# A change to a kernel

A Trainium2 kernel in Tile. Each change is traced through the code before it is run; then its result is given, and at the end why.

## The inputs

From the reference program:

~~~python
D_MODEL = 1024
BATCH = 1
SEQ = 512
DEPTH = 1
GRID_W = 64
CTX_LEN = 256
N_MIX_GROUPS = 4
D_GROUP = D_MODEL // N_MIX_GROUPS
D_MIX = N_MIX_GROUPS * D_GROUP
A_HEADS = 4
A_QK = 32
A_V = D_GROUP // A_HEADS
Q_BLOCK = 128
ROPE_BASE = 10000.0
B_HEADS = 4
B_DIM = D_GROUP // B_HEADS
WIN_R = 8
WIN_C = 16
POOL_SIZES = (2, 4, 8, 16)
POOL_CH = D_GROUP // len(POOL_SIZES)
HY_CH = D_GROUP
HY_ORDER = 2
HY_SHORT = 3
HY_BANDS = 16
HY_EMB = 1 + 2 * HY_BANDS
HY_HIDDEN = 64
HY_SIN_FREQ = 1.0
HY_MIN_DECAY = math.log(1e-2) / 1.5
HY_MAX_DECAY = math.log(1e-2) / 0.3
D_IN = 2 * A_HEADS * 2 * A_QK + A_HEADS * A_V + 3 * B_HEADS * B_DIM + D_GROUP + (HY_ORDER + 1) * HY_CH
N_EXPERTS = 16
N_EXPERT_GROUPS = 4
TOPK_GROUPS = 1
TOP_K = 2
D_EXPERT = 512
EPS = 1e-6
kernel_name = 'hybrid_diffusion_parallel_heads_moe'
F32 = jnp.float32
_drawn_inputs = setup_inputs
def setup_inputs(seed: int = 0) -> dict:
    key = jax.random.key(seed)
    ks = iter(jax.random.split(key, 40))
    def nrm(shape, s):
        return s * jax.random.normal(next(ks), shape, F32)
    return {
        'x': nrm((BATCH, SEQ, D_MODEL), 1.0),
        'c': nrm((BATCH, D_MODEL), 1.0),
        'ctx': nrm((BATCH, CTX_LEN, D_MODEL), 1.0),
        'c_ctx': nrm((D_MODEL,), 1.0),
        'norm1_g': 1.0 + nrm((DEPTH, D_MODEL), 0.1),
        'norm2_g': 1.0 + nrm((DEPTH, D_MODEL), 0.1),
        'ada_w': nrm((DEPTH, D_MODEL, 6 * D_MODEL), 0.5 * D_MODEL ** -0.5),
        'ada_b': nrm((DEPTH, 6 * D_MODEL), 0.02),
        'w_in': nrm((DEPTH, D_MODEL, D_IN), D_MODEL ** -0.5),
        'w_out': nrm((DEPTH, D_MIX, D_MODEL), D_MIX ** -0.5),
        'a_lambda': nrm((DEPTH, 4, A_QK), 0.1),
        'a_subln_g': 1.0 + nrm((DEPTH, A_V), 0.1),
        'b_rpb': nrm((DEPTH, B_HEADS, 2 * WIN_R - 1, 2 * WIN_C - 1), 0.1),
        'pool_w': nrm((DEPTH, len(POOL_SIZES), POOL_CH, POOL_CH), POOL_CH ** -0.5),
        'pool_scale': 1.0 + nrm((DEPTH, D_GROUP), 0.1),
        'hy_short_w': nrm((DEPTH, HY_SHORT, (HY_ORDER + 1) * HY_CH), 0.5),
        'hy_short_b': nrm((DEPTH, (HY_ORDER + 1) * HY_CH), 0.02),
        'hy_f_w1': nrm((DEPTH, HY_EMB, HY_HIDDEN), HY_EMB ** -0.5),
        'hy_f_b1': nrm((DEPTH, HY_HIDDEN), 0.1),
        'hy_f_w2': nrm((DEPTH, HY_HIDDEN, HY_HIDDEN), HY_HIDDEN ** -0.5),
        'hy_f_b2': nrm((DEPTH, HY_HIDDEN), 0.1),
        'hy_f_w3': nrm((DEPTH, HY_HIDDEN, HY_ORDER * 2 * HY_CH), HY_HIDDEN ** -0.5),
        'hy_f_b3': nrm((DEPTH, HY_ORDER * 2 * HY_CH), 0.1),
        'hy_skip': nrm((DEPTH, HY_ORDER, HY_CH), 0.5),
        'router_w': nrm((D_MODEL, N_EXPERTS), D_MODEL ** -0.5),
        'router_b': nrm((N_EXPERTS,), 0.01),
        'moe_w1': nrm((DEPTH, N_EXPERTS, D_MODEL, D_EXPERT), D_MODEL ** -0.5),
        'moe_w3': nrm((DEPTH, N_EXPERTS, D_MODEL, D_EXPERT), D_MODEL ** -0.5),
        'moe_w2': nrm((DEPTH, N_EXPERTS, D_EXPERT, D_MODEL), D_EXPERT ** -0.5),
        'final_g': 1.0 + nrm((D_MODEL,), 0.1),
    }
def setup_inputs(seed=0):
    import zlib
    import numpy as np
    out = dict(_drawn_inputs(seed))
    spreads = {}
    factors = {'a_lambda': 8.0, 'b_rpb': 32.416, 'a_subln_g': 3.203, 'pool_scale': 3.227}
    for name, (base, spread) in spreads.items():
        noise = np.random.default_rng([zlib.crc32(name.encode()), seed]).standard_normal(out[name].shape)
        drawn = base * np.exp(spread * noise) if base else spread * noise
        out[name] = jnp.asarray(drawn.astype(out[name].dtype))
    for name, factor in factors.items():
        out[name] = (out[name] * factor).astype(out[name].dtype)
    return out
~~~

## The kernel

This version passes the check below. Parts that the changes do not touch are left out, as marked.

~~~python
import math
from contextlib import ExitStack
import concourse.bass as bass
import concourse.tile as tile
from concourse import mybir
from concourse._compat import with_exitstack
F32 = mybir.dt.float32
F32R = mybir.dt.float32r
I32 = mybir.dt.int32
AF = mybir.ActivationFunctionType
ALU = mybir.AluOpType
AX = mybir.AxisListType
PSUM = bass.MemoryType.PSUM
DRAM = bass.MemoryType.DRAM
S = 512
# ... lines 16 to 30 left out
C_ID, C_ROT, C_BONE, C_ONES, C_LT = 0, 128, 256, 384, 512
# ... lines 32 to 41 left out
def tile_hybrid_block(ctx, tc, ins, out):
    nc = tc.nc
    V, A, G, T, SY = nc.vector, nc.scalar, nc.gpsimd, nc.tensor, nc.sync
# ... lines 45 to 50 left out
    def classes(pool, *sizes):
        def get(shape, dt, name, bufs=None):
            n = 4 * math.prod(shape[1:])
            for size, cnt in sizes:
                if n <= size:
                    return pool.tile(shape, dt, tag=f"c{size}", name=name, bufs=cnt)
            raise ValueError(name)
        return get
# ... lines 59 to 64 left out
        T.matmul(ps, a[0], b[0], start=start, stop=False)
        T.matmul(ps, a[0], b[1], start=False, stop=False)
        T.matmul(ps, a[1], b[0], start=False, stop=stop)
# ... lines 68 to 73 left out
    dr = ctx.enter_context(tc.tile_pool(name="dr", bufs=1, space=DRAM))
    NRAW, NWH = 2, 2
    class Weights:
        def __init__(self, srcs, ahead=2, tags=("raw",)):
            self.srcs, self.ahead, self.tags = srcs, ahead, tags
            self.raw, self.hi, self.ld, self.n = {}, {}, {}, 0
        def load(self, upto):
            for i in range(len(self.raw), min(upto, len(self.srcs))):
# ... lines 82 to 84 left out
                self.ld[i] = SY.dma_start(t, self.srcs[i][0])
                self.raw[i] = t
        def split(self, upto):
            for i in range(len(self.hi), min(upto, len(self.srcs))):
                self.load(i + 1)
                if not self.srcs[i][1]:
# ... lines 91 to 94 left out
                if len(self.srcs[i]) > 2:
                    self.srcs[i][2](self.raw[i])
                split(hi, lo, self.raw[i], self.srcs[i][1])
                self.hi[i] = [hi, lo]
        def next(self):
            self.n += 1
            return self.get(self.n - 1)
        def get(self, i):
            self.load(i + 1 + self.ahead)
            self.split(i + 1)
            if self.hi[i] is None:
                return self.raw[i]
            return self.hi[i]
    def behind(ins, first, sync=True):
        kind = mybir.DependencyClass.Sync if sync else mybir.DependencyClass.NoSync
        tc.add_manual_dep(ins.ins, first.ins.name, mybir.DependencyInfo(kind, mybir.DependencyReason.DATA),
# ... lines 111 to 127 left out
    SY.dma_start(cvec, ins["cc"])
    ca = cst.tile([128, NC_A], F32, name="ca")
    SY.dma_start(ca, ins["ca"])
    ident = ca[:, C_ID:C_ID + 128]
    rotp = ca[:, C_ROT:C_ROT + 128]
    bone = ca[:, C_BONE:C_BONE + 128]
    ones = ca[:, C_ONES:C_ONES + 128]
# ... lines 135 to 139 left out
    vec = cst.tile([128, ins["vec"].shape[1]], F32, name="vec")
    SY.dma_start(vec, ins["vec"])
# ... lines 142 to 147 left out
    G.dma_start(w1s, ins["hw1"])
    w2s = cst.tile([64, 66], F32, name="w2s")
    G.dma_start(w2s, ins["hw2"])
    epsb = cst.tile([128, 1], F32, name="epsb")
    V.memset(epsb, EPS)
    xd, cd = ins["x"], ins["ctx"]
# ... lines 154 to 161 left out
    rowd = dr.tile([4, 1024], F32, name="rowd")
# ... lines 163 to 166 left out
    def xbank(name, shape=(128, 512)):
        return psx.tile(list(shape), F32, tag="x", name=name, bufs=2)
    def jbank(name, shape=(128, 512)):
        return psx.tile(list(shape), F32, tag="j", name=name, bufs=2)
    def tbank(name, shape=(128, 512)):
        return pst.tile(list(shape), F32, tag="t", name=name, bufs=4)
    W1 = Weights([(ins["ada1"][c], None) for c in range(8)], ahead=5, tags=("raw", "wh", "wl"))
    htp, htp_s = open_pool("htp", "right")
    def hslot(i, shape, name):
        return htp.tile(shape, F32R, tag=f"h{i}", name=name, bufs=1)
# ... lines 177 to 179 left out
        A.activation(dst, ssq, AF.Sqrt, scale=1.0 / n, bias=epsb)
        V.reciprocal(dst, dst)
    def load_x(src, nt, first=None):
        xs = []
        for j in range(nt):
            t = t1.tile([128, 1024], F32, tag="xin", name="xin", bufs=6)
            d = SY.dma_start(t, src[j * 128:(j + 1) * 128, :])
            if first is not None:
                behind(d, first, False)
            xs.append(t)
# ... lines 190 to 203 left out
    SY.dma_start(zt, ins["zt"])
    w3s = fw([65, 1024], F32, "w3s")
    SY.dma_start(w3s, ins["hw3"])
    dec = fw([128, 4, 256], F32, "dec")
    SY.dma_start(dec, ins["dec"])
# ... lines 209 to 212 left out
    SY.dma_start(skp, ins["skip"].partition_broadcast(128))
    dftf = [[dftp.tile([128, 2, 4, 128], F32R, name=f"fwd{ft}{q}") for q in range(2)] for ft in range(2)]
    def sine(dst, p, bias):
        u = fw([64, 512], F32, "su")
        k = fw([64, 512], F32, "sk")
        V.tensor_scalar(u, p, bias, None, op0=ALU.add)
        V.tensor_scalar(k, u, TWO_PI_INV, MAGIC, op0=ALU.mult, op1=ALU.add)
        V.tensor_scalar(k, k, MAGIC, None, op0=ALU.subtract)
        V.scalar_tensor_tensor(u, k, -PI_A, u, op0=ALU.mult, op1=ALU.add)
        V.scalar_tensor_tensor(u, k, -PI_B, u, op0=ALU.mult, op1=ALU.add)
        V.scalar_tensor_tensor(u, k, -PI_C, u, op0=ALU.mult, op1=ALU.add)
        V.tensor_scalar(u, u, PI_MAX, -PI_MAX, op0=ALU.min, op1=ALU.max)
        A.activation(dst, u, AF.Sin)
    def filters():
        p = xbank("f1", (64, 512))
        T.matmul(p, w1s, zt, start=True, stop=True)
# ... lines 229 to 232 left out
        p = xbank("f2", (64, 512))
# ... lines 234 to 238 left out
        for n in range(2):
            hh = fw([128, 4, 2, 256], F32, "hh")
            sqs = fw([128, 2, 256], F32, "sqs")
            for j in range(4):
                p = xbank("f3")
                T.matmul(p, h2[:, j * 128:(j + 1) * 128], w3s[:, n * 512:(n + 1) * 512], start=True, stop=True)
                V.tensor_tensor(hh[:, j], p.rearrange("p (a c) -> p a c", a=2),
                                dec[:, j, None, :].to_broadcast([128, 2, 256]), op=ALU.mult)
# ... lines 247 to 250 left out
                if n == 0 and j in (1, 2):
                    for q in range(2):
                        behind(G.dma_start(dftf[j - 1][q], ins["dftf"][:, j - 1, q]), W1.ld[LD_D])
# ... lines 254 to 261 left out
            ss = xbank("ss", (128, 256))
            for dd in range(2):
                T.matmul(ss, ones, sqs[:, dd, :], start=(dd == 0), stop=(dd == 1))
# ... lines 265 to 268 left out
            for ft in range(2):
                fwd = dftf[ft]
                pk = []
                for m in range(4):
                    p = xbank("fk", (128, 256))
                    for st in range(2):
                        j = (m % 2) * 2 + st
                        mm3(p, [w[:, st, m, :] for w in fwd], [w[:, j] for w in hsp["s" if m < 2 else "d"]],
                            st == 0, st == 1)
                    if m % 2 == 0:
                        t2 = fw([128, 2, 256], F32, "fk")
                        pk.append(t2)
                    V.tensor_tensor(t2[:, m % 2], p, rn, op=ALU.mult)
                    if m == 0:
                        V.scalar_tensor_tensor(t2[:, 0], skp[:, n], 1.0 / 512.0, t2[:, 0], op0=ALU.mult, op1=ALU.add)
                    yield m % 2
                k = fw([128, 4, 256], F32, "kt")
                G.tensor_add(k[:, 0, :], pk[0][:, 0], pk[0][:, 1])
                G.tensor_add(k[:, 1, :], pk[1][:, 0], pk[1][:, 1])
                G.tensor_sub(k[:, 2, :], pk[0][:, 0], pk[0][:, 1])
                G.tensor_sub(k[:, 3, :], pk[1][:, 1], pk[1][:, 0])
# ... lines 290 to 295 stand in the diff
    sel = cst.tile([34, 2], F32, name="sel")
    V.memset(sel, 0.0)
    for q in (0, 32):
        V.tensor_copy(sel[q:q + 2], ident[q:q + 2, q:q + 2])
    adr = [t1.tile([34, 256], F32, name=f"adr{i}") for i in range(2)]
    for t in adr:
        V.memset(t, 0.0)
    def ada1():
        for c in range(8):
            wv = W1.next().rearrange("p (k n) -> p k n", k=8)
            p = jbank("ad", (34, 256))
            for k in range(8):
                q = k % 2 * 32
                T.matmul(p[q:q + 2], sl[:, k, :], wv[:, k, :], start=(k < 2), stop=(k >= 6))
# ... lines 310 to 315 left out
        V.tensor_tensor(md, pm, adab[:, :, None].to_broadcast([128, 16, 2]), op=ALU.add)
        V.tensor_scalar_add(m1, md[:, 8:16, :], 1.0)
        V.tensor_tensor(m1, m1, n1g[:, :, None].to_broadcast([128, 8, 2]), op=ALU.mult)
    def modulate(xs, vi):
        nt = len(xs)
        n = nt * 128
        for k in range(8):
            p = tbank("xt")
            for j in range(nt):
                T.transpose(p[:, j * 128:(j + 1) * 128], xs[j][:, k * 128:(k + 1) * 128], ident)
# ... lines 326 to 331 left out
            V.tensor_scalar(hf[:, :n], p[:, :n], m1[:, k, vi:vi + 1], md[:, k, vi:vi + 1], op0=ALU.mult, op1=ALU.add)
# ... lines 333 to 336 left out
        for _ in range(n):
            next(g, None)
    some(flt, 3)
    norm_x(xs_l)
    ad1 = ada1()
    some(ad1, 4)
    some(flt, 5)
    run(ad1)
    hT = [[hslot(q * 2 + i, [128, 4, 512], f"ht{q}{i}") for i in range(2)] for q in range(2)]
    hC = [hslot(4 + q, [128, 8, 256], f"hc{q}") for q in range(2)]
    xs_c = load_x(cd, 2, W1.ld[7])
    run(modulate(xs_l, 0))
    norm_x(xs_c)
# ... lines 350 to 393 stand in the diff
            t = t.rearrange("p (k n) -> p k n", k=4)
            g = gb["g1"][:, None, half * 512:(half + 1) * 512].to_broadcast([128, 4, 512])
# ... lines 396 to 402 stand in the diff
    def flush():
        while fins:
            ada_fin(*fins.pop())
    def mid(g, get):
        k = GS.index(g) + 1
# ... lines 408 to 419 stand in the diff
        return [t.rearrange("p (k n) -> p k n", k=8) for t in w]
    def proj_T(g, with_ctx, use, get=None):
        w = proj_w(g)
        for m in range(2):
            pl = jbank("pl")
            for k in range(8):
                mm3(pl, [t[:, k, m * 128:(m + 1) * 128] for t in w], [hT[q][k // 4][:, k % 4, :] for q in range(2)],
                    k == 0, k == 7)
                if k % 2 == 1:
                    yield
            pc = None
            if with_ctx:
                pc = jbank("pc", (128, 256))
# ... lines 433 to 437 left out
            if m == 0:
                mid(g, get)
            use(m, pl, pc)
    def proj_N(g, use, get):
        w = proj_w(g)
        for j in range(6):
            p = jbank("pn", (128, 256))
# ... lines 445 to 450 left out
            if j == 2:
                mid(g, get)
            use(j, p)
    mixt, put = {}, []
    def put_mix(get, kt_, src):
# ... lines 456 to 459 left out
        put.append(kt_)
        t = get([128, 2, 512], F32R, "mx")
        split(t[:, 0], t[:, 1], src)
        SY.dma_start(mixd[kt_ // 2, :, :, kt_ % 2, :], f(t[:]))
# ... lines 464 to 474 left out
    def use_aqk(dst, rope, scale=1.0):
        def use(m, pl, pc):
# ... lines 477 to 480 left out
            t = pw([128, 512], F32, "at")
# ... lines 482 to 490 left out
            for i in range(2):
                SY.dma_start(dst[i, m * 128:(m + 1) * 128, :], f(qs[:, i, :n]))
        return use
    def put_v(dst, get):
        def use(j, p):
            t = get([128, 256], F32, "bvs")
            (A.copy if j % 2 else V.tensor_copy)(t, p)
            SY.dma_start(dst[j * 128:(j + 1) * 128, :], t)
        return use
    def projA():
        rope = pw([128, 2, 512], F32, "rope")
        G.dma_start(rope, ins["rope"])
# ... lines 503 to 515 left out
    def short_conv(u, g, m, pl):
# ... lines 517 to 519 left out
        A.activation(u, hb, AF.Identity, scale=shw[:, 6 + ct:7 + ct], bias=shb[:, ct:ct + 1])
        V.scalar_tensor_tensor(u[:, 1:512], hb[:, 0:511], shw[:, ct:ct + 1], u[:, 1:512], op0=ALU.mult, op1=ALU.add)
        V.scalar_tensor_tensor(u[:, 0:511], hb[:, 1:512], shw[:, 12 + ct:13 + ct], u[:, 0:511], op0=ALU.mult,
                               op1=ALU.add)
    def tr_time(u):
        p = sbank("ut")
        uu = u.rearrange("p (s q) -> p s q", q=2)
        for j in range(4):
            T.transpose(p[:, j * 128:(j + 1) * 128], uu[:, (j % 2) * 128:(j % 2) * 128 + 128, j // 2], ident)
# ... lines 529 to 542 left out
    for par in range(2):
        for q in range(2):
            G.dma_start(dfti[par][q], ins["dfti"][:, par, q])
    def spectra(n, src, ys, n0, n1):
        for ft in range(2):
            fwd = dftf[ft]
            K = hw([128, 4, 256], F32, "kt")
            SY.dma_start(K, kspec[n, ft])
            bank = xbank if ft == 0 else sbank
            pe, po = bank("pe"), bank("po")
            for par, pp in ((0, pe), (1, po)):
                for cs in range(2):
                    for st in range(2):
                        mm3(pp[:, cs * 256:(cs + 1) * 256],
                            [w[:, st, cs * 2 + par, :] for w in fwd],
# ... lines 558 to 585 left out
            ys.append(y)
            if ft == 1:
                yield n1 - n1 // 2
    def hyconv():
# ... lines 590 to 592 left out
        for par in range(2):
            p = xbank("pz")
            gi = dfti[par]
            for st in range(2):
                for ft in range(2):
                    for cs in range(2):
                        mm3(p[:, st * 256:(st + 1) * 256],
                            [gi[q][:, ft, cs, st * 128:(st + 1) * 128] for q in range(2)],
                            [ys[ft][:, q, par * 2 + cs, :] for q in range(2)],
                            ft == 0 and cs == 0, ft == 1 and cs == 1)
# ... lines 603 to 608 left out
        for m in range(2):
            p = xbank("py")
            for par in range(2):
                for ft in range(2):
                    for cs in range(2):
                        mm3(p[:, par * 256:(par + 1) * 256],
                            [ys[ft][:, q, par * 2 + cs, m * 128:(m + 1) * 128] for q in range(2)],
                            [dfti[par][q][:, ft, cs, :] for q in range(2)],
                            ft == 0 and cs == 0, ft == 1 and cs == 1)
            o = hw([128, 512], F32, "mo")
            for par in range(2):
                V.tensor_tensor(o.rearrange("p (c q r) -> p q r c", q=2, r=8)[:, par],
                                p[:, par * 256:(par + 1) * 256].rearrange("p (r c) -> p r c", r=8),
                                x2c[:, m, :].rearrange("p (r c q) -> p q r c", r=8, q=2)[:, par], op=ALU.mult)
# ... lines 623 to 637 left out
    SY.dma_start(gb["g1"], rowd[0].partition_broadcast(128))
# ... lines 639 to 643 left out
    def attnA():
        avs = aw([128, 6, 256], F32, "av")
        SY.dma_start(avs, avd.rearrange("(j p) c -> p j c", p=128))
        tiles = [(h, qt) for h in range(4) for qt in range(4)]
        qk, ss, st = {}, {}, {}
        def load(h):
            qs = aw([96, 2, 512], F32R, "qst")
            ks = aw([96, 2, 768], F32R, "kst")
            for cmp in range(2):
                r0 = h * 64 + cmp * 32
                for i, (qi, ki) in enumerate(((0, 0), (1, 0), (0, 1))):
                    SY.dma_start(f(qs[i * 32:(i + 1) * 32, cmp, :]), qd[qi, r0:r0 + 32, :])
                    SY.dma_start(f(ks[i * 32:(i + 1) * 32, cmp, :]), kd[ki, r0:r0 + 32, :])
# ... lines 657 to 664 left out
        def av(h, qp, aT):
            po = xbank("poA", (128, 256))
# ... lines 667 to 670 left out
        def soft(ti, h, qt):
# ... lines 672 to 675 left out
            for cmp in range(2):
                s = ss.pop((h, qt, cmp))
# ... lines 678 to 680 left out
                if ti + 1 < 16:
                    scores(*tiles[ti + 1], cmp)
# ... lines 683 to 688 left out
            V.scalar_tensor_tensor(a, e[:, 1, :], l[:, 1:2], a, op0=ALU.mult, op1=ALU.add)
            prob[h, qt] = a
            yield 1
        def outp(h, qt):
            a = prob.pop((h, qt))
# ... lines 694 to 699 left out
            for g in range(2):
                n = 4 if g == 0 else 2
                p = xbank("tA", (128, n * 128))
                for i in range(n):
                    c = g * 4 + i
                    T.transpose(p[:, i * 128:(i + 1) * 128], a[:, c * 128:(c + 1) * 128], ident)
# ... lines 706 to 712 left out
            if qt == 3 and h % 2 == 1:
# ... lines 714 to 717 left out
                p = xbank("msA")
# ... lines 719 to 722 left out
                V.tensor_scalar(o2, o2, sub_g, 0.8, op0=ALU.mult, op1=ALU.mult)
# ... lines 724 to 729 left out
        for ti, (h, qt) in enumerate(tiles):
            yield from soft(ti, h, qt)
            if ti >= LAG:
                yield from outp(*tiles[ti - LAG])
        for ti in range(16 - LAG, 16):
            yield from outp(*tiles[ti])
# ... lines 736 to 749 left out
        A.activation(q, pl, AF.Copy, scale=-0.125)
# ... lines 751 to 754 left out
    G.dma_start(icn, ins["icnt"])
    pwt = cst.tile([128, 2, 128], F32, name="pwt")
    G.dma_start(pwt, ins["poolw"])
    late = []
    def use_pool(m, pl, pc):
# ... lines 760 to 770 left out
            G.tensor_add(s4[64:128, 2:527], s2[64:128, 1:526], s2[64:128, 3:528])
            G.tensor_mul(sm[64:128], s4[64:128, PAD:PAD + 512], icn[64:128, 0, :])
        else:
            G.tensor_add(s4[:, 2:527], s2[:, 1:526], s2[:, 3:528])
            G.tensor_add(s2[:, 4:525], s4[:, 2:523], s4[:, 6:527])
            G.tensor_mul(sm[0:64], s2[0:64, PAD:PAD + 512], icn[0:64, 1, :])
            G.tensor_add(s4[64:128, 8:520], s2[64:128, 4:516], s2[64:128, 12:524])
            G.tensor_mul(sm[64:128], s4[64:128, PAD:PAD + 512], icn[64:128, 1, :])
        G.tensor_sub(sm, sm, ub[:, PAD:PAD + 512])
        def fin():
            p = jbank("pp")
            T.matmul(p, pwt[:, m, :], sm, start=True, stop=True)
            o = pw([128, 512], F32, "po")
            A.activation(o.rearrange("p (c r) -> p r c", r=8), p.rearrange("p (r c) -> p r c", r=8), AF.Copy,
# ... lines 785 to 794 stand in the diff
        for i, _ in enumerate(proj_N(5, put_v(bvd, pw), pw)):
            if i in (2, 3):
                late.pop(0)()
            yield
# ... lines 799 to 805 stand in the diff
        pw_s.close()
        htp_s.close()
        rel["rt"], _s = open_pool("rt", "right")
        ctx.enter_context(_s)
        rel["r2"], rel["r2_s"] = open_pool("r2", "right")
        for g in range(2):
            mixt[g] = rel["r2"].tile([128, 2, 2, 512], F32R, tag="r2", name=f"mix{g}", bufs=2)
        for kt_ in put:
            if kt_ < 4:
                G.dma_start(f(mixt[kt_ // 2][:, :, kt_ % 2]), mixd[kt_ // 2, :, :, kt_ % 2])
        bp_, rel["bp"] = open_pool("bp", "right")
        def bw(shape, dt, name, n):
            return bp_.tile(shape, dt, tag=name, name=name, bufs=n)
        far = [bw([128, 2, 512], F32R, "bq", 1), bw([128, 2, 768], F32R, "bk", 1)]
        bvs = [(bw([128, 6, 128], F32, "bv", 2), bw([128, 3, 128], F32, "bvx", 2)) for _ in range(2)]
        b1 = [bw([128, 4, 256], F32, "bias", 2) for _ in range(2)]
        e1 = bw([128, 4, 256], F32, "eT", NET)
        o1 = bw([128, 512], F32, "oB", 2)
        tiles = [(h, qt) for h in range(4) for qt in range(4)]
        ld, sB, st = {}, {}, {}
        def load(hp):
            if hp == 0:
                bk, bq = near["bk"], near["bq"]
            else:
                bq, bk = far
                SY.dma_start(f(bk[:]), bkd)
                SY.dma_start(f(bq[:]), bqd)
            bv, bvx = bvs[hp]
            cs_ = slice(hp * 128, hp * 128 + 128)
            SY.dma_start(bv, bvd[:, cs_].rearrange("(j p) c -> p j c", p=128))
            SY.dma_start(bvx, bvd[64:448, cs_].rearrange("(j p) c -> p j c", p=128))
            ld[hp] = (bq, bk, bv, bvx)
        def load_bias(h):
            bias = b1[h] if h < 2 else bw([128, 4, 256], F32, "bias", 2)
            SY.dma_start(bias, ins["bias"][h])
            ld["b", h] = bias
        def scores(h, qt):
            bq, bk, _, _ = ld[h // 2]
            rr = slice((h % 2) * 64, (h % 2) * 64 + 64)
            p = jbank("sB")
# ... lines 846 to 854 left out
        for ti, (h, qt) in enumerate(tiles):
            if qt == LQ and h + 1 < 4:
                load_bias(h + 1)
            if ti == LT:
                load(1)
            if qt == 0 and h % 2 == 0:
                st["os"] = o1 if h == 0 else bw([128, 512], F32, "oB", 2)
            _, _, bv, bvx = ld[h // 2]
            bias = ld["b", h]
            p = sB.pop((h, qt))
            e = bw([128, 512], F32, "eB", NEB)
            ml = cst.tile([128, 4], F32, tag="ml", name="ml", bufs=6)
            V.tensor_sub(e[:, :256], p[:, :256], bias[:, qt, :])
            A.copy(e[:, 256:], p[:, 256:])
            V.tensor_reduce(ml[:, 0:1], e, axis=AX.X, op=ALU.min)
            A.activation(e, e, AF.Exp, scale=-1.0, bias=ml[:, 0:1], accum_out=ml[:, 1:2])
            V.reciprocal(ml[:, 1:2], ml[:, 1:2])
            A.activation(e, e, AF.Copy, scale=ml[:, 1:2])
            yield 1
# ... lines 874 to 886 stand in the diff
            eT = st["eT"]
            p = xbank("tB")
            for i in range(4):
                T.transpose(p[:, i * 128:(i + 1) * 128], e[:, i * 128:(i + 1) * 128], ident)
            (A.copy if ti % 2 else V.tensor_copy)(eT[:, :, qq * 128:qq * 128 + 128],
                                                  p.rearrange("p (c q) -> p c q", q=128))
            if qq == 1:
                yield 1
                qp = qt // 2
                po = xbank("poB", (128, 256))
                for i in range(2):
                    T.matmul(po, bv[:, 4 + i, :], eT[:, 2 + i, :], start=(i == 0), stop=False)
                for q2 in range(2):
# ... lines 900 to 909 left out
    def load_mix(pool, g):
        mixt[g] = pool.tile([128, 2, 2, 512], F32R, name=f"mix{g}")
        SY.dma_start(f(mixt[g][:]), mixd[g])
# ... lines 913 to 917 left out
    for n in attnA():
        acc_ += n * RATE
        while acc_ >= 1:
# ... lines 921 to 931 left out
    def wo_unit(w, half, j, kh, ks):
        p = psb.tile([128, 512], F32, tag="w", name="pw", bufs=4)
        for k in ks:
            mt = mixt[kh * 2 + k // 2]
            mm3(p, [mt[:, q, k % 2, j * 128:(j + 1) * 128] for q in range(2)],
                [w[q].rearrange("p (k n) -> p k n", k=4)[:, k, :] for q in range(2)], k == ks[0], k == ks[-1])
        xv = xl[j][:, half * 512:(half + 1) * 512]
        V.tensor_add(xv, p, xv)
    w2 = []
    def wout1():
        for g in (3, 2):
            load_mix(wd_, g)
        for j in range(4):
            SY.dma_start(xl[j], xd[j * 128:(j + 1) * 128, :])
        SY.dma_start(rw, ins["rw"])
        SY.dma_start(n2b, ins["n2g"].partition_broadcast(128))
# ... lines 948 to 950 left out
        for half in range(2):
            w = W2.next()
            for j in range(4):
                wo_unit(w, half, j, 1, (2, 3, 0, 1))
                yield
        for half in range(2):
            w2.append(W2.next())
            for j in range(4):
                wo_unit(w2[half], half, j, 0, (0, 1, 2))
# ... lines 960 to 973 left out
    def brow(i, name):
        t = we([128, 1024], F32, name)
        SY.dma_start(t, rowd[i].partition_broadcast(128))
# ... lines 977 to 979 left out
    V.scalar_tensor_tensor(mcol[:, 1], mcol[:, 1], 1.0, n2c, op0=ALU.add, op1=ALU.mult)
    rwb = we([128, 8, 16], F32, "rwb")
    V.tensor_tensor(rwb, rw, mcol[:, 0, :, None].to_broadcast([128, 8, 16]), op=ALU.mult)
# ... lines 983 to 985 left out
    p = jbank("b16", (128, 16))
    T.matmul(p, ones, rsum, start=True, stop=True)
    A.copy(b16, p)
    rw2 = rt_.tile([128, 8, 16], F32, name="rw2")
    V.tensor_tensor(rw2, rw, mcol[:, 1, :, None].to_broadcast([128, 8, 16]), op=ALU.mult)
    sh2b, sc2b = brow(1, "sh2b"), brow(2, "sc2b")
    V.scalar_tensor_tensor(sc2b, sc2b, 1.0, n2b, op0=ALU.add, op1=ALU.mult)
    plT = {}
    def rlogit(j, half):
        p = psb.tile([128, 512], F32, tag="w", name="tH", bufs=4)
        for i in range(4):
            k = half * 4 + i
            T.transpose(p[:, i * 128:(i + 1) * 128], xl[j][:, k * 128:(k + 1) * 128], ident)
        ht = we([128, 4, 128], F32, "htr")
        A.copy(ht, p.rearrange("p (c q) -> p c q", q=128))
        if half == 0:
            plT[j] = jbank("plT", (16, 128))
        for i in range(4):
            k = half * 4 + i
            T.matmul(plT[j], rw2[:, k, :], ht[:, i, :], start=(k == 0), stop=(k == 7))
    put_h = {}
    def rnorm(j):
# ... lines 1008 to 1010 left out
        A.activation(s1, xv, AF.Square, accum_out=r)
# ... lines 1012 to 1014 left out
        p = xbank("pl2", (128, 16))
        T.transpose(p, lt, ident[0:16, 0:16])
        V.scalar_tensor_tensor(lg[:, j, :], p, r, b16, op0=ALU.mult, op1=ALU.add)
        G.dma_start(xld[j * 128:(j + 1) * 128, :], xv)
        hl = we([128, 1024], F32, "hl")
        for n in range(2):
            cs_ = slice(n * 512, n * 512 + 512)
            V.scalar_tensor_tensor(hl[:, cs_], xv[:, cs_], r, sc2b[:, cs_], op0=ALU.mult, op1=ALU.mult)
# ... lines 1023 to 1026 left out
    units = [(j, half) for j in range(4) for half in range(2)]
    for n, (j, half) in enumerate(units):
        wo_unit(w2[half], half, j, 0, (3,))
        if n > 0:
            rlogit(*units[n - 1])
            if half == 0:
# ... lines 1033 to 1049 left out
    b4 = lambda t: t[:, None, :].to_broadcast([128, 4, 16])
    mx = small([128, 4, 1], "r_mx")
    V.tensor_reduce(mx, lg, axis=AX.X, op=ALU.max)
    sco = small([128, 4, 16], "r_sc")
    V.tensor_tensor(sco, lg, mx.to_broadcast([128, 4, 16]), op=ALU.subtract)
# ... lines 1055 to 1058 left out
    V.tensor_reduce(mx, sco, axis=AX.X, op=ALU.add)
    V.reciprocal(mx, mx)
    V.tensor_tensor(sco, sco, mx.to_broadcast([128, 4, 16]), op=ALU.mult)
    sel = small([128, 4, 16], "r_sel")
    V.tensor_tensor(sel, sco, b4(rbias), op=ALU.add)
# ... lines 1064 to 1069 left out
    V.tensor_reduce(fl(gs), pr, axis=AX.X, op=ALU.max)
    def ranks(dst, src, n, nm):
        t = small([128, n, 4, 2, 4], "rk" + nm)
        o = src[:, :, None, :].to_broadcast([128, n, 4, 4])
        m = src[:, :, :, None].to_broadcast([128, n, 4, 4])
        V.tensor_tensor(t[:, :, :, 0, :], o, m, op=ALU.is_equal)
        V.tensor_tensor(t[:, :, :, 1, :], o, m, op=ALU.is_gt)
        V.tensor_tensor(t[:, :, :, 0, :], t[:, :, :, 0, :], bef[:, None].to_broadcast([128, n, 4, 4]), op=ALU.mult)
# ... lines 1078 to 1085 left out
    for k in range(2):
        V.scalar_tensor_tensor(jg(oh[:, k]), jg(erk), float(k), gm.to_broadcast([128, 16, 4]), op0=ALU.is_equal,
                               op1=ALU.mult)
    M = small([128, 4, 16], "r_M")
    V.tensor_add(M, oh[:, 0], oh[:, 1])
    pc_ = xbank("pcnt", (128, 64))
    T.matmul(pc_, ones, fl(M), start=True, stop=True)
    pp_ = xbank("ppos", (128, 64))
    T.matmul(pp_, ltri, fl(M), start=True, stop=True)
# ... lines 1095 to 1098 left out
    V.scalar_tensor_tensor(key, cnt, 16.0, ekey, op0=ALU.mult, op1=ALU.add)
    cmp_ = small([128, 16, 16], "r_cmp")
    V.tensor_tensor(cmp_, key[:, None, :].to_broadcast([128, 16, 16]),
                    key[:, :, None].to_broadcast([128, 16, 16]), op=ALU.is_gt)
    rk = small([128, 16], "r_rk")
    V.tensor_reduce(rk, cmp_, axis=AX.X, op=ALU.add)
# ... lines 1105 to 1108 left out
    V.tensor_scalar(un, rk, ND_LO - 0.5, -3.0, op0=ALU.is_gt, op1=ALU.mult)
# ... lines 1110 to 1121 left out
    def place(get, base, op):
        s_ = get([128, 4, 16], F32, "p_s")
        v_ = get([128, 4, 16], F32, "p_v")
        V.scalar_tensor_tensor(s_, pos, 1.0 / 128.0, b4(base), op0=ALU.mult, op1=ALU.add)
        V.scalar_tensor_tensor(v_, pos, -1.0 / 64.0, b4(un), op0=ALU.mult, op1=op)
        V.tensor_mul(s_, s_, v_)
        t_ = get([128, 2, 4, 16], F32, "p_t")
        V.tensor_tensor(t_, oh, s_[:, None].to_broadcast([128, 2, 4, 16]), op=ALU.mult)
        sk = get([128, 8], F32, "p_sk")
        V.tensor_reduce(sk.rearrange("p (k j) -> p k j", k=2), t_, axis=AX.X, op=ALU.add)
        q_ = get([128, 8], F32, "p_q")
        V.tensor_scalar(q_, sk, MAGIC, None, op0=ALU.add)
        V.tensor_scalar(q_, q_, MAGIC, None, op0=ALU.subtract)
        r_ = get([128, 8], F32, "p_r")
        V.tensor_sub(r_, sk, q_)
        V.tensor_scalar(r_, r_, 128.0, 128.0 * HALF, op0=ALU.mult, op1=ALU.add)
        return q_, r_
    def spread(ohp, q_, r_, msk, k4, nt):
        o = V.tensor_tensor(ohp[:, k4], iota[:, None, :].to_broadcast([128, 4, 128]),
                        r_[:, k4, None].to_broadcast([128, 4, 128]), op=ALU.is_equal)
        V.tensor_tensor(msk[:, k4], iota[:, None, 0:nt].to_broadcast([128, 4, nt]),
                        q_[:, k4, None].to_broadcast([128, 4, nt]), op=ALU.is_equal)
        return o
    def lookup(p, ohp, oht, msk, val, k4, after=None, vafter=None):
        nt, nv = msk.shape[2], val.shape[2]
        o = V.tensor_tensor(oht[:, k4], msk[:, k4, None, :].to_broadcast([128, 4, nv, nt]),
                        val[:, k4, :, None].to_broadcast([128, 4, nv, nt]), op=ALU.mult)
# ... lines 1149 to 1161 left out
    pid = xbank("pid", (128, 1, NS))
# ... lines 1163 to 1167 left out
    V.tensor_scalar(ids, pid, OOB, None, op0=ALU.add)
    NXG = 2
    order = [0, 1, 2, 8, 3, 9, 10, 4, 11, 5, 12, 6, 13, 7, 14, 15]
    tiles = []
    for s in order:
        for q in range(2 if ND_LO <= s < ND_LO + ND else 1):
            col = s + q + (s > ND_LO) + (s > ND_LO + 1)
            tiles.append((s, q, s < ND_LO or s >= NE - NSM or (s == ND_LO + 1 and q == 1), col))
# ... lines 1176 to 1181 left out
        return G.indirect_dma_start(out=xg[0:rows], out_offset=None, in_=hld[:, :],
                                    in_offset=bass.IndirectOffsetOnAxis(ap=tab["ids"][0:rows, 0, tix:tix + 1], axis=0),
                                    bounds_check=511, oob_is_err=False)
# ... lines 1185 to 1188 left out
    behind(V.tensor_tensor(tt, oh, sco[:, None].to_broadcast([128, 2, 4, 16]), op=ALU.mult), crit, False)
    V.tensor_reduce(gate, tt, axis=AX.X, op=ALU.add)
# ... lines 1191 to 1193 left out
    V.tensor_tensor(gate, gate, gsum[:, None, :].to_broadcast([128, 2, 4]), op=ALU.mult)
# ... lines 1195 to 1200 left out
    pgt = jbank("pgt", (128, 2, NS))
# ... lines 1202 to 1207 left out
    behind(V.tensor_tensor(cmp_, rk[:, None, :].to_broadcast([128, 16, 16]),
                           iota[:, 0:16, None].to_broadcast([128, 16, 16]), op=ALU.is_equal), crit, False)
    V.tensor_tensor(cmp_, cmp_, iota[:, None, 0:16].to_broadcast([128, 16, 16]), op=ALU.mult)
    eos = small([128, 16], "r_eos")
    V.tensor_reduce(eos, cmp_, axis=AX.X, op=ALU.add)
# ... lines 1213 to 1215 left out
    behind(V.tensor_scalar(cap, un, -64.0, None, op0=ALU.mult), crit, False)
    cd = small([128, 16], "r_cd")
    V.tensor_sub(cd, cnt, cap)
    nx = small([128, 16], "r_nx")
    V.tensor_scalar(nx, cd, 0.5, None, op0=ALU.is_gt)
    for th in (128.5, 256.5, 384.5):
        V.scalar_tensor_tensor(nx, cd, th, nx, op0=ALU.is_gt, op1=ALU.add)
# ... lines 1223 to 1225 left out
    V.tensor_tensor_scan(xi, nx, zz, 0.0, op0=ALU.add, op1=ALU.add)
# ... lines 1227 to 1240 left out
    mw = ins["moe_w"]
    mwr = mw.rearrange("e c p n -> (e c p) n")
    g2b = rb_.tile([128, 1024], F32, tag="gb", name="g2b", bufs=1)
    SY.dma_start(g2b, rowd[3].partition_broadcast(128))
    def x_prep(xg, get, small=False):
        r = 64 if small else 128
        xT = get([128, 8, r], F32, "xT")
        for g in range(2):
            p = psm.tile([128, 4, r], F32, tag="tp", name="tpx", bufs=2)
            for i in range(4):
                k = g * 4 + i
                T.transpose(p[:, i, :], xg[0:r, k * 128:(k + 1) * 128], ident[0:r, 0:r])
# ... lines 1253 to 1257 left out
    def R(key, ins):
        rec.setdefault(key, ins)
        return ins
# ... lines 1261 to 1270 left out
    def up(st, c, w):
        if c == 0:
            tag, n = st.get("pt", ("h", 2))
# ... lines 1274 to 1278 left out
    def act(st, tix, get):
        ph = st["ph"]
        r = 128
        if st["small"]:
            r = 64
            sb = get([64, 2, 512], F32, "hsum")
# ... lines 1285 to 1288 left out
        hs = get([r, 512], F32, "hs")
        z = "z" if st is sts[-1] else "-"
        R("si" + z, A.activation(hs, ph[:, 0], AF.Silu))
        R("st" + z, V.scalar_tensor_tensor(hs, hs, tab["gsl"][0:r, tix:tix + 1], ph[:, 1], op0=ALU.mult, op1=ALU.mult))
        st["hs"] = hs
    def act_t(st, get):
        r = 64 if st["small"] else 128
        p = psm.tile([128, 4, r], F32, tag="tp", name="tph", bufs=2)
        for i in range(4):
            R("xt%d" % i + ("z" if st is sts[-1] else "-"),
              T.transpose(p[:, i, :], st["hs"][:, i * 128:(i + 1) * 128], ident[0:r, 0:r]))
        z = "z" if st is sts[-1] else "-"
        st["hx"] = get([128, 4, r], F32, "hx")
# ... lines 1302 to 1313 left out
                st["py"] = [p[:, 0], psm.tile([128, 512], F32, tag="tp", name="y1", bufs=2)]
# ... lines 1315 to 1330 left out
    def finish(st, tix, get, parts=1):
        r = 64 if st["small"] else 128
        ysb = get([r, 1024], F32, "ysb")
# ... lines 1334 to 1343 left out
        G.indirect_dma_start(out=xld[:, :],
                             out_offset=bass.IndirectOffsetOnAxis(ap=tab["ids"][0:r, 0, tix:tix + 1], axis=0),
                             in_=ysb, in_offset=None, bounds_check=511, oob_is_err=False, compute_op=ALU.add)
    AHEAD = 3
    LAST = 2
    of = lambda s: [t for t, x in enumerate(tiles) if x[0] == s]
# ... lines 1350 to 1361 left out
    for i, (t, c) in enumerate(steps):
        k = (tiles[t][0], c)
        if k not in chunks:
            chunks.append(k)
# ... lines 1366 to 1368 left out
    def paced(ins):
        if len(flight) >= 3:
            tc.add_manual_dep(ins.ins, flight[-3].ins.name,
                              mybir.DependencyInfo(mybir.DependencyClass.Sync, mybir.DependencyReason.DATA),
                              reason="loads in flight")
        flight.append(ins)
# ... lines 1375 to 1386 left out
    def load_w(t, s, c):
        if s < 2:
            src = mw[s, c]
        else:
            if s not in eids:
                eids[s] = SY.value_load(eosi[0:1, s:s + 1], min_val=0, max_val=NE - 1)
            src = mw[bass.ds(eids[s], 1), c].rearrange("e p n -> p (e n)")
        if (s, c) not in byc:
            paced(SY.dma_start(t, src))
            return
        src = mw[bass.ds(eids[s], 1), 4:6].rearrange("e c p (k n) -> p (e c) k n", k=2)
        for cs_ in cuts((s, c)):
            o = (c - 4) * 512
            for i in range(2):
                ld = SY.dma_start(k4v(t)[:, 2 * i:2 * i + 2, cs_], src[:, i, :, o + cs_.start:o + cs_.stop])
            flight.append(ld)
# ... lines 1403 to 1412 left out
    def ensure(k, i):
        while k not in raws or (len(raws) < len(chunks) and
# ... lines 1415 to 1429 left out
    V.tensor_copy(dup, ident[:, None, 0:64].to_broadcast([128, 2, 64]))
# ... lines 1431 to 1443 left out
    def dense_oh():
        t = mo_.tile([128, NDN, 512], F32R, tag="xg", name="ohd", bufs=NXG)
        for i in range(NDN):
            ohd.append(t[:, i])
# ... lines 1448 to 1450 left out
    def dense_y(st, get, n, cs):
        if n == 0:
            st["yd"] = [get([64, 1024], F32, "ysb"), get([128, 1024], F32R, "yhi")]
        for c in cs:
# ... lines 1455 to 1476 left out
    for i, (t, c) in enumerate(steps):
# ... lines 1478 to 1480 left out
        while prepped[0] < len(tiles) and first[prepped[0]] <= i + AHEAD:
# ... lines 1482 to 1503 left out
    half = lambda t, i: t[:, (i % 2) * 1024:(i % 2) * 1024 + 1024]
    big, n = [], len(chunks)
    while len(big) < 5:
        if ring[n % NS_][0] not in (rc_, wsp):
            big.append(ring_tile(n, "fin"))
        n += 1
    xvs = [half(big[j // 2], j) for j in range(4)]
    os_ = [half(big[2 + j // 2], j) for j in range(4)]
    fg = half(big[4], 0)
    r0 = [cst.tile([128, 2], F32, name=f"xr{j}") for j in range(4)]
    SY.dma_start(fg, ins["fg"].partition_broadcast(128))
    def last(skip=0):
        for j in range(4):
            o = SY.dma_start(xvs[j], xld[j * 128:(j + 1) * 128, :])
            if j == 0:
                behind(o, flight[-1], False)
        for n in range(2):
# ... lines 1521 to 1523 left out
            for j in range(4):
# ... lines 1525 to 1534 left out
                R(f"t{j}", V.scalar_tensor_tensor(o[:, H[1]], xv[:, H[1]], r, fg[:, H[1]], op0=ALU.mult, op1=ALU.mult))
                for h in H:
                    SY.dma_start(out[j * 128:(j + 1) * 128, h], o[:, h])
# ... lines 1538 to 1548 left out
    with tc.If(nxv > 0):
# ... lines 1550 to 1559 left out
        for i in range(6):
            V.tensor_scalar(wi[:, :, i], xe, 768.0, 128.0 * i, op0=ALU.mult, op1=ALU.add)
        V.tensor_tensor(wi, wi, tokid[:, 0:1, None].to_broadcast([128, NX, 6]), op=ALU.add)
# ... lines 1563 to 1565 left out
        V.tensor_sub(xb, xi, nx)
        V.scalar_tensor_tensor(xb, cap, -1.0 / 128.0, xb, op0=ALU.mult, op1=ALU.add)
# ... lines 1568 to 1572 left out
        for nm, val in (("i", vid), ("g", vg)):
# ... lines 1574 to 1579 left out
            px.append(p)
# ... lines 1581 to 1609 left out
def _consts():
# ... lines 1611 to 1637 left out
    row = (t_of // 64).astype(f32)
    col = (t_of % 64).astype(f32)
    ang = np.concatenate([row[:, None] * inv, col[:, None] * inv], axis=-1).astype(f32)
    cs = np.stack([np.cos(ang), np.sin(ang)], 0).astype(f32)
    c["rope"] = np.ascontiguousarray(cs[:, :, i % 16].transpose(2, 0, 1))
# ... lines 1643 to 1656 left out
    wo = 2 * np.pi * (2 * s + 1)[:, None] * fr[None, :] / 1024
    mats = [np.cos(we), np.cos(wo), np.sin(we), np.sin(wo), np.cos(we).T, np.sin(we).T]
# ... lines 1659 to 1667 left out
    ti = np.arange(S)
    for w in (2, 4, 8, 16):
        cnt.append(np.clip(ti + w // 2, 0, S) - np.clip(ti - w // 2, 0, S))
# ... lines 1671 to 1673 left out
def _layout(inp):
# ... lines 1675 to 1702 left out
    d["ada2"] = ada[:, 2048:].reshape(4, 2, 128, 4, 1024).transpose(3, 0, 2, 1, 4).reshape(4, 4, 128, 2048)
    d["adab2"] = g["ada_b"][0, 2048:].reshape(4, 1024)
    d["w_in"] = g["w_in"][0].reshape(8, 128, 10, 256).transpose(2, 1, 0, 3).reshape(10, 128, 2048)
    d["w_out"] = g["w_out"][0].reshape(2, 4, 128, 2, 512).transpose(3, 0, 2, 1, 4).reshape(4, 128, 2048)
# ... lines 1707 to 1752 left out
~~~

## The check

Each version is built for the chip and then run in the instruction-level simulator with its race detector on. The run must end, and the outputs must be finite and agree with the reference within bounds. A version can fail by a data race, a semaphore race, a deadlock, NaN or inf, wrong values, a read of memory that it has not written, or a refusal by the build. The simulator fills memory that was never written with NaN and refuses most reads of bytes that still belong to an earlier tile. Tile gives a tile its slot at its first write; tiles of one tag take their slots in the order in which the code first writes them, while other ready work may be reordered; a deadlock over slots is found when the kernel is built. The race detector takes semaphore waits and drains, with what follows from them, as order. Queue order serves between TensorE's matmuls and transposes, except in the row-tile case below; on another engine it does not order a compute instruction's write after an earlier compute instruction's read, whatever the distance. It also counts as data races, when nothing orders them, two engines on one PSUM bank and 32-partition quadrant, reads included; two matmuls from different row tiles of one tiling mode into one bank and quadrant; and two Pool instructions in which different Q7 cores both read or both write the same 16 partitions, the cores being counted from each operand's start partition. A wait on an engine's compute instruction covers its earlier compute instructions. Most reads of SBUF or PSUM bytes last written under another tensor's name are refused, padding included.

## Change 1, to the kernel above

~~~diff
--- before.py
+++ after.py
@@ -290,6 +290,8 @@
                 G.dma_start(kspec[n, ft], k)
     sl = cst.tile([128, 8, 2], F32, name="sl")
     A.activation(sl, cvec, AF.Silu)
+    sl32 = htp.tile([128, 8, 32], F32, name="sl32")
+    V.tensor_copy(sl32, sl[:, :, 0:1].to_broadcast([128, 8, 32]))
     pm = pst.tile([128, 16, 2], F32, tag="t", name="pm", bufs=4)
     md = cst.tile([128, 16, 2], F32, name="md")
     m1 = cst.tile([128, 8, 2], F32, name="m1")
@@ -350,44 +352,44 @@
     run(modulate(xs_c, 1))
     t1_s.close()
     sbank = tbank
-    def ada_acc(get, i):
-        acc = get([128, 1024], F32, "acc") if get else htp.tile([128, 1024], F32, tag="acc", name="acc", bufs=1)
-        G.memset(acc, 0.0)
-        SY.dma_start(acc[0:1, :], ins["adab2"][i:i + 1, :])
+    def ada_acc(i):
+        acc = htp.tile([64, 512], F32, tag="acc", name="acc", bufs=1)
+        V.memset(acc, 0.0)
+        for q in range(2):
+            SY.dma_start(acc[q * 32:q * 32 + 1, :], ins["adab2"][i:i + 1, q * 512:(q + 1) * 512])
         return acc
-    def ada_step(t, acc, c):
-        for k in range(2):
-            V.scalar_tensor_tensor(acc, t[:, k * 1024:(k + 1) * 1024], sl[:, c * 2 + k, 0:1], acc, op0=ALU.mult,
-                                   op1=ALU.add)
+    def ada_steps(cs, ts, acc):
+        p = xbank("ad2", (64, 512))
+        n = len(cs) * 2
+        for e in range(n):
+            t = ts[e // 2][:, (e % 2) * 1024:(e % 2) * 1024 + 1024]
+            w = sl32[:, cs[e // 2] * 2 + e % 2, :]
+            for q in range(2):
+                T.matmul(p[q * 32:q * 32 + 32], w, t[:, q * 512:(q + 1) * 512], start=(e == 0), stop=(e == n - 1))
+        V.tensor_add(acc, p, acc)
     mcol = cst.tile([128, 2, 8], F32, name="mcol")
     def ada_fin(i, acc):
         for q in range(2):
-            p = jbank("mr", (1, 512))
-            T.matmul(p, ones[:, 0:1], acc[:, q * 512:(q + 1) * 512], start=True, stop=True)
-            V.tensor_copy(acc[0:1, q * 512:(q + 1) * 512], p)
-        A.dma_start(rowd[i:i + 1, :], acc[0:1, :])
+            A.dma_start(rowd[i:i + 1, q * 512:(q + 1) * 512], acc[q * 32:q * 32 + 1, :])
         if i in (1, 2):
-            p = jbank("rcol", (128, 8))
+            p = xbank("rcol", (128, 8))
             for k in range(8):
-                T.transpose(p[:, k:k + 1], acc[0:1, k * 128:(k + 1) * 128], ident[0:1, 0:1])
+                q = k // 4 * 32
+                T.transpose(p[:, k:k + 1], acc[q:q + 1, k % 4 * 128:k % 4 * 128 + 128], ident[q:q + 1, q:q + 1])
             V.tensor_copy(mcol[:, i - 1], p)
     GS = (1, 0, 9, 7, 8, 2, 4, 6, 5, 3)
-    ADA_N = {1: 1, 0: 1, 9: 1, 7: 2, 8: 2, 2: 2, 4: 2, 6: 2, 5: 2, 3: 1}
+    ADA_N = {0: 2, 9: 2, 7: 2, 8: 2, 2: 2, 4: 2, 6: 2, 5: 2}
     ada_seq = [(i, c) for i in range(4) for c in range(4)]
     ada_at = {}
-    srcs, at = [(ins["w_in"][GS[0]], G)], {GS[0]: 0}
+    srcs, at = [(ins["w_in"][GS[0]], V)], {GS[0]: 0}
     for g, nx in zip(GS, GS[1:] + (None,)):
         if nx is not None:
             at[nx] = len(srcs)
-            srcs.append((ins["w_in"][nx], G))
+            srcs.append((ins["w_in"][nx], V))
         ada_at[g] = [ada_seq.pop(0) for _ in range(ADA_N.get(g, 0))]
         for i, c in ada_at[g]:
             at[i, c] = len(srcs)
             srcs.append((ins["ada2"][i, c], None))
-    rest = [(i, c) for i, c in ada_seq]
-    for i, c in rest:
-        at[i, c] = len(srcs)
-        srcs.append((ins["ada2"][i, c], None))
     at["wo"] = len(srcs)
     def gate_w(half):
         def go(t):
@@ -396,7 +398,7 @@
             V.tensor_tensor(t, t, g, op=ALU.mult)
         return go
     gb = {}
-    srcs += [(ins["w_out"][half * 2 + kh], G, gate_w(half)) for kh in (1, 0) for half in range(2)]
+    srcs += [(ins["w_out"][half * 2 + kh], V, gate_w(half)) for kh in (1, 0) for half in range(2)]
     W2 = Weights(srcs)
     acc_of = {}
     fins = []
@@ -408,12 +410,16 @@
         flush()
         if k < len(GS):
             W2.split(at[GS[k]] + 1)
-        for i, c in ada_at[g]:
-            if c == 0:
+        seq = list(ada_at[g])
+        while seq:
+            i = seq[0][0]
+            cs = [c for i_, c in seq if i_ == i]
+            seq = seq[len(cs):]
+            if cs[0] == 0:
                 flush()
-                acc_of[i] = ada_acc(None, i)
-            ada_step(W2.get(at[i, c]), acc_of[i], c)
-            if c == 3:
+                acc_of[i] = ada_acc(i)
+            ada_steps(cs, [W2.get(at[i, c]) for c in cs], acc_of[i])
+            if cs[-1] == 3:
                 fins.append((i, acc_of[i]))
     def proj_w(g):
         w = W2.get(at[g])
@@ -785,10 +791,6 @@
                          scale=psc[:, m:m + 1])
             put_mix(pw, 4 + m, o)
         late.append(fin)
-    a2 = lambda i: [(ins["ada2"][i, c], None) for c in range(4)]
-    ad = a2(0) + a2(1) + a2(2) + a2(3)
-    wo = [(ins["w_out"][half * 2 + kh], G) for kh in (1, 0) for half in range(2)]
-    pin = lambda g: [(ins["w_in"][g], G)]
     def projB():
         yield from proj_T(4, True, use_bk, pw)
         yield from proj_T(6, False, use_pool, pw)
@@ -799,7 +801,6 @@
         yield from proj_T(3, False, use_bq, pw)
         flush()
         W2.n = at["wo"]
-    R0, RK = 0, 1
     LQ, LT = 2, 5
     NET, NEB = 2, 5
     def attnB():
@@ -874,13 +875,6 @@
             if ti + 2 < 16:
                 scores(*tiles[ti + 2])
             yield 1
-            if rest and ti >= R0 and ti % RK == 0:
-                i, c = rest.pop(0)
-                if c == 0:
-                    acc_of[i] = ada_acc(lambda s, d, n: bw(s, d, n, 1), i)
-                ada_step(W2.get(at[i, c]), acc_of[i], c)
-                if not rest:
-                    fins.append((i, acc_of[i]))
             qq = qt % 2
             if qq == 0:
                 st["eT"] = e1 if ti == 0 else bw([128, 4, 256], F32, "eT", NET)
~~~

### Trace

1. Hunks in order.
   - Hunk 1: new `sl32`, [128, 8, 32] fp32 in `htp`, written by a VectorE broadcast copy of `sl[:, :, 0:1]`.
   - Hunk 2a: `acc` shrinks from [128, 1024] to [64, 512]. Its bias halves are loaded into rows 0 and 32 by two `SY` DMAs, and its memset moves to VectorE.
   - Hunk 2b: `ada_step` (VectorE multiply-add) becomes `ada_steps`: TensorE matmuls into an `xbank` of [64, 512], then one VectorE add.
   - Hunk 2c: `ada_fin` loses the `ones` reduction. Two DMAs write `rowd`, and the transposes read rows 0 and 32 into an `xbank` "rcol".
   - Hunk 2d: `ADA_N` and `srcs` are changed, `rest` is gone, and the split engine goes from `G` to `V`.
   - Hunk 3: the `w_out` sources use `V`.
   - Hunk 4: `mid` groups the chunks by `i`.
   - Hunks 5 to 7: unused lists, `R0, RK` and the `rest` work in `attnB` are removed.

2. `sl32`. `htp` is opened before `sl`, and `sl` is fully written by `A.activation(sl, cvec, AF.Silu)` just above. The copy reads [128, 8, 1] with step 0 over 32, and writes 1 KiB per partition in SBUF. Does it outlive its pool? Its last use is in `ada_steps`, reached only from `mid`, and `htp_s.close()` stands after the projections. `acc` shrinks from 4 KiB to 2 KiB per partition in the same pool, so net space falls. Closed.

3. Schedule of chunks. `GS` is 1, 0, 9, 7, 8, 2, 4, 6, 5, 3. Groups 1 and 3 get none and the eight others get 2 each, so 16 in all, equal to `ada_seq`. Group 0 takes (0,0),(0,1); group 9 takes (0,2),(0,3); group 5 takes (3,2),(3,3). So `rest` would be empty and its removal loses no chunk. In `mid`, each group has one `i`: `cs` is [0, 1] or [2, 3]. `cs[0] == 0` creates `acc`, and `cs[-1] == 3` appends to `fins`. The final `flush()` after group 3 comes before `htp_s.close()`. Every chunk is therefore consumed before the pool closes.

4. Weight slots. With `NRAW` at 2, can the two `W2.get` calls block? For group 0, `srcs` is [w_in1, w_in0, w_in9, ada(0,0), ada(0,1), w_in7, ...]. The first call takes index 3 and loads up to index 5; the second takes index 4 and loads up to index 6. If the raw tag has two slots, index 5 waits for the slot of index 3 and index 6 for that of index 4. The matmuls that free them need only indices 3, 4, `sl32` and a bank, none of which waits on 5 or 6. First writes of the tag stay in code order, and TensorE work may be scheduled while those loads wait. No cycle appears. The tile line of `load` is left out, so the count is not confirmed, but two tiles live at once need no more than two slots.

5. Matmuls in `ada_steps`. `n` is 4. At e = 0, `t` is the first half of chunk `cs[0]` and `w` is `sl32[:, cs[0]*2, :]`, K = 128, M = 32, N = 512. Outputs are `p[0:32]` and `p[32:64]`. e = 3 uses chunk `cs[1]`, second half, index `cs[1]*2+1`, with `stop`. Does the second `start=True` wipe the first group's bits? The Trainium skill's PSUM page states that the zero region is the bank times the quadrants written, so quadrants 0 and 1 are independent. Both matmuls span all 128 rows, so there is one row tile and two column tiles, which the same page allows in one bank on disjoint partitions. 512 fp32 fill one bank exactly.

6. The add. `V.tensor_add(acc, p, acc)` has one PSUM input and one SBUF input, [64, 512] each, both starting at partition 0. All 64 rows of `p` are written, 32 identical copies per half. All of `acc` is memset before the row DMAs. Row 0 holds bias plus columns 0..511, row 32 bias plus 512..1023, so each is the wanted sum without the old cross-partition reduction. Values agree in structure with the old form. Tile orders memset, DMA, add and the PSUM release.

7. `rowd` writes: `acc[0:1]` goes to columns 0..511 and `acc[32:33]` to 512..1023 of row `i`. Both have length 512, matching. `acc` has one buffer, and the next `ada_acc` follows a `flush()`, so the earlier tile's readers are all in the code before the new first write.

8. Transposes in `ada_fin` for i = 1 and 2. The lines are `q = k // 4 * 32` and `T.transpose(p[:, k:k + 1], acc[q:q + 1, k % 4 * 128:...], ident[q:q + 1, q:q + 1])`. Trips:
   - k = 0: q = 0, input partition 0, output column 0 over 128 partitions.
   - k = 3: q = 0, columns 384..511 of `acc`, output column 3.
   - k = 4: q = 32, input partition 32, output column 4.
   - k = 7: q = 32, output column 7.

   Values and indices are right: k = 4 stands for row columns 512..639. Data and identity start on the same partition each time. But K is 1, so each instruction sits in a 32-row tile: k = 0..3 in row tile 0, k = 4..7 in row tile 32. All eight write the same `rcol` bank in all four quadrants.

9. Is k = 3 ordered with k = 4 by anything? Columns 3 and 4 are disjoint, so there is no data dependence, and both are on TensorE. Queue order does not serve across row tiles of one tiling mode that write one bank and quadrant. The skill's PSUM page says different row tiles may not access one bank at the same time and that software must keep them apart, with a `PSUM_COLLISION` measured. Tile gives two TensorE instructions queue order only. No instruction on another engine stands between k = 3 and k = 4; the single `V.tensor_copy(mcol[:, i - 1], p)` follows k = 7. The old code used `acc[0:1]` for all k, a single row tile, so this conflict is new. The finding is a pair of unordered writes to one bank and quadrant.

10. Remaining places. `ada1` also uses rows 0 and 32 of a bank, but as output partitions with K = 128, so it is not a witness for step 8. Splits on `V` rather than `G` alter the engine only; the body of `split` is left out. The removed `attnB` block took its `acc` and loads with it, and `W2.n = at["wo"]` still points at the `w_out` entries. The deleted lists have no use in the printed lines.

11. Weighing. Shapes, sums and slots hold in the printed lines, and no build refusal was found. The fault is certain on every schedule, since nothing stands between the transposes of row tile 0 and row tile 32 into `rcol`. It should first be met at i = 1. The forecast is that the race detector reports a PSUM conflict between two TensorE writes.

Verdict before the run: it fails with a data race (chance of passing: 7 in 100).

### Result

The version failed with a data race.

~~~text
PsumBankConflict: PSUM bank conflict (core 0): PE WRITE(rcol_1599) and the earlier PE WRITE(rcol_1599) both use PSUM bank 0, partitions 0-31, and nothing orders them: the earlier instruction is PE instruction #798 and engine PE is only synchronized with PE instructions through #722. PSUM collision: two Tensor Engine matmuls from different row tiles (stationary operands at SBUF partitions 0 and 32, tiling mode 32x128) write the same PSUM bank quadrant (partitions 0-127 and 0-127) without ordering. The PE array runs different row tiles of one tiling mode concurrently; on trn2 this is NRT error 1004 (PSUM_COLLISION) at 4 or more fp32 columns per matmul and silently wrong sums at 1-2 columns.
Prior Instruction I-1603 :  PE Matmult out=[dt.float32@rcol_1599_set+3:[[8, 128], [1, 1]]] in=[dt.float32@ca_68_set:[[812, 1], [1, 1]], dt.float32@acc_1200_set+384:[[512, 1], [1, 128]]] start_tensor_calc=True stop_tensor_calc=True is_transpose=True tile_size=(32, 128) tile_position=(0, 0) 
Current Instruction I-1604 :  PE Matmult wait:S[DMAHW6_49]>=96 out=[dt.float32@rcol_1599_set+4:[[8, 128], [1, 1]]] in=[dt.float32@ca_68_set+26016:[[812, 1], [1, 1]], dt.float32@acc_1200_set+16384:[[512, 1], [1, 128]]] start_tensor_calc=True stop_tensor_calc=True is_transpose=True tile_size=(32, 128) tile_position=(32, 0) 
~~~

## Trying a fix

Steps 8 and 9 found this fault. I-1603 is k = 3, reading `acc` from partition 0 into column 3; I-1604 is k = 4, reading from partition 32 into column 4. Both fill `rcol_1599` in bank 0. A repair must give each row tile its own PSUM tile.

~~~diff
--- before.py
+++ after.py
@@ -373,9 +373,10 @@
             A.dma_start(rowd[i:i + 1, q * 512:(q + 1) * 512], acc[q * 32:q * 32 + 1, :])
         if i in (1, 2):
-            p = xbank("rcol", (128, 8))
-            for k in range(8):
-                q = k // 4 * 32
-                T.transpose(p[:, k:k + 1], acc[q:q + 1, k % 4 * 128:k % 4 * 128 + 128], ident[q:q + 1, q:q + 1])
-            V.tensor_copy(mcol[:, i - 1], p)
+            for q in range(2):
+                p = xbank("rcol", (128, 4))
+                r = q * 32
+                for k in range(4):
+                    T.transpose(p[:, k:k + 1], acc[r:r + 1, k * 128:(k + 1) * 128], ident[r:r + 1, r:r + 1])
+                V.tensor_copy(mcol[:, i - 1, q * 4:q * 4 + 4], p)
     GS = (1, 0, 9, 7, 8, 2, 4, 6, 5, 3)
     ADA_N = {0: 2, 9: 2, 7: 2, 8: 2, 2: 2, 4: 2, 6: 2, 5: 2}
~~~

Each `rcol` tile now receives transposes from one row tile only. The second takes the other `x` slot, or waits for the first copy if it takes the same one. Columns 0..3 and 4..7 of `mcol` keep their values. The new risk is one more tile of tag `x` in each of two calls; each is released by its own copy, so no cycle is expected. A later fault that the first one hid is the larger risk. Chance of passing: 83 in 100.

The patched version passed the check.

The run confirms the cause, and the patch cures the fault in the simulator (it was not run on a chip). "A repair must give each row tile its own PSUM tile" is too strict: reading every transpose from one row tile would also do. The patch adds one `rcol` tile and one VectorE copy per call with `i` 1 or 2, and the second tile waits for the first copy only if it gets the same slot. The change's 32-row layout stays.

## Why change 1 failed

TensorE instructions of different row tiles of one tiling mode that write one PSUM bank and quadrant need a wait or a drain between them, even at disjoint columns; the rule stands in the check's text and in the Trainium skill's PSUM page. Before the change, one start partition for all eight transposes made queue order enough. A run on a chip may go wrong too: the page reports silently wrong sums at 1-2 columns per matmul, and each transpose writes one column.

The trace in hindsight. The forecast was right. Step 8 found the two row tiles, and step 9 decided the case by naming k = 3 against k = 4, the very pair in the message. Recounted: eight groups with 2 chunks make 16, `n` is 4, the first `ada2` chunks are indices 3 and 4, and `sl32` is 1024 bytes per partition. Step 4 rested on the left-out tile line of `load` and step 10 on the left-out body of `split`. The patched version differs from the failing one only in `ada_fin`, so its pass settles those doubts for the simulator.

To carry over. When a change moves a small TensorE operand to another start partition such as 32, check whether matmuls or transposes from different row tiles of one tiling mode now write one PSUM bank and quadrant, since queue order does not separate them.
